# A change to a kernel

A Trainium2 kernel in raw Bass for eight cores. Each change is traced through the code before it is run; then its result is given, and at the end why.

## The inputs

From the reference program:

~~~python
D_MODEL = 1024
BATCH = 8
SEQ = 2048
DEPTH = 2
DEC_BATCH = 128
DEC_SEQ = 1
PAST_LEN = 16384
PAGE_SIZE = 128
N_MIXERS = 2
N_POOL_LAYERS = (DEPTH + N_MIXERS - 1) // N_MIXERS
N_CONV_LAYERS = DEPTH // N_MIXERS
POOL_WINDOWS = (2, 4, 8, 16)
N_POOL_GROUPS = len(POOL_WINDOWS)
POOL_GROUP = D_MODEL // N_POOL_GROUPS
POOL_STATE = max(POOL_WINDOWS) - 1
CONV_WIDTH = 3
CONV_STATE = CONV_WIDTH - 1
D_CONV = D_MODEL
D_FF = 4 * D_MODEL
N_MEM = 256
MEM_HEADS = 4
MEM_HEAD_DIM = D_MODEL // MEM_HEADS
EPS = 1e-6
kernel_name = "hybrid_pool_shortconv_memxattn_step"
def setup_inputs(seed: int = 0) -> dict:
    key = jax.random.key(seed)
    ks = jax.random.split(key, 24)
    f32 = jnp.float32
    nrm = lambda k, shape, s: jax.random.normal(k, shape, f32) * s
    gain = lambda k, shape: 1.0 + 0.05 * jax.random.normal(k, shape, f32)
    mem_shape = (DEPTH, DEC_BATCH, N_MEM, MEM_HEADS, MEM_HEAD_DIM)
    return {
        "x_prompt": nrm(ks[0], (BATCH, SEQ, D_MODEL), 1.0),
        "x_sample": nrm(ks[1], (DEC_BATCH, DEC_SEQ, D_MODEL), 1.0),
        "state_pool": nrm(ks[2], (N_POOL_LAYERS, DEC_BATCH, POOL_STATE, D_MODEL), 1.0),
        "state_conv": nrm(ks[3], (N_CONV_LAYERS, DEC_BATCH, CONV_STATE, D_CONV), 1.0),
        "cache_mem_k": nrm(ks[4], mem_shape, 1.0),
        "cache_mem_v": nrm(ks[5], mem_shape, 1.0),
        "mem_prompt": nrm(ks[6], (BATCH, N_MEM, D_MODEL), 1.0),
        "g_mix": gain(ks[7], (DEPTH, D_MODEL)),
        "g_attn": gain(ks[8], (DEPTH, D_MODEL)),
        "g_mem": gain(ks[9], (DEPTH, D_MODEL)),
        "g_ffn": gain(ks[10], (DEPTH, D_MODEL)),
        "g_final": gain(ks[11], (D_MODEL,)),
        "w_pool": nrm(ks[12], (N_POOL_LAYERS, N_POOL_GROUPS, POOL_GROUP, POOL_GROUP), POOL_GROUP ** -0.5),
        "pool_scale": 0.5 + 0.1 * jax.random.normal(ks[13], (N_POOL_LAYERS, D_MODEL), f32),
        "w_conv_in": nrm(ks[14], (N_CONV_LAYERS, D_MODEL, 3 * D_CONV), D_MODEL ** -0.5),
        "w_conv": nrm(ks[15], (N_CONV_LAYERS, CONV_WIDTH, D_CONV), CONV_WIDTH ** -0.5),
        "w_conv_out": nrm(ks[16], (N_CONV_LAYERS, D_CONV, D_MODEL), D_CONV ** -0.5),
        "w_q": nrm(ks[17], (DEPTH, D_MODEL, D_MODEL), D_MODEL ** -0.5),
        "w_kv": nrm(ks[18], (DEPTH, D_MODEL, 2 * D_MODEL), D_MODEL ** -0.5),
        "w_o": nrm(ks[19], (DEPTH, D_MODEL, D_MODEL), D_MODEL ** -0.5),
        "w_up": nrm(ks[20], (DEPTH, D_MODEL, D_FF), D_MODEL ** -0.5),
        "w_down": nrm(ks[21], (DEPTH, D_FF, D_MODEL), D_FF ** -0.5),
    }
~~~

## The kernel

This version passes the check below. Parts that the changes do not touch are left out, as marked.

~~~python
import contextlib
from bisect import bisect_right
import numpy as np
import concourse.bass as bass
import concourse.mybir as mybir
from concourse.bass_utils import run_bass_kernel_spmd
F32 = mybir.dt.float32
BF16 = mybir.dt.bfloat16
AF = mybir.ActivationFunctionType
ALU = mybir.AluOpType
AX = mybir.AxisListType
PE, ACT, DVE, POOL, SP = "pe", "act", "dve", "pool", "sp"
NCORES = 8
D = 1024
NCH = 8
SEQ = 2048
NS = 16
NTOK = SEQ + NS
NMEM = 256
EPS = 1e-6
PSB = 1 << 24
MEM_BYTES = 212736
TILES = [(0, 416, 416, 0), (416, 416, 416, 0), (832, 416, 416, 0), (1248, 416, 416, 0), (1664, 400, 384, 16)]
NT = len(TILES)
TW = 416
R_MIX, R_ATTN, R_MEM, R_FFN, R_FINAL, R_PSCALE, R_WCONV = 0, 2, 4, 6, 8, 9, 10
NGV = 13
NBC = 4 * 160 + 4 * 48
TAIL = 128
POOL_WINDOWS = (2, 4, 8, 16)
N_ATT_S = (7, 8)
class V:
    __slots__ = ("ap", "ivs", "excl")
    def __init__(self, ap, ivs, excl=False):
        self.ap, self.ivs, self.excl = ap, ivs, excl
class Op:
# ... lines 37 to 39 left out
    def __init__(self):
        self.w, self.rc, self.rd = None, {}, []
    def copy(self):
        s = Seg()
        s.w, s.rc, s.rd = self.w, dict(self.rc), list(self.rd)
        return s
class Tracker:
    def __init__(self):
        self.bounds = [0, 1 << 40]
        self.segs = [Seg()]
    def _split(self, x):
        i = bisect_right(self.bounds, x) - 1
        if self.bounds[i] == x:
            return i
        self.bounds.insert(i + 1, x)
        self.segs.insert(i + 1, self.segs[i].copy())
        return i + 1
    def access(self, lo, hi, op, write, deps):
        i = self._split(lo)
        j = self._split(hi)
        for s in self.segs[i:j]:
            if s.w is not None and not (write and (s.rc or s.rd)):
                deps.add(s.w)
            if write:
# ... lines 64 to 66 left out
            else:
                if op.kind == "d":
                    s.rd.append(op)
                else:
                    s.rc[op.eng] = op
class Prog:
    def __init__(self):
        self.q = {e: [] for e in (PE, ACT, DVE, POOL, SP)}
        self.tr = Tracker()
        self.chan_count = {}
        self.last = {}
    def add(self, eng, kind, fn, reads, writes, chan=None, after=()):
        op = Op()
        op.eng, op.kind, op.fn, op.chan = eng, kind, fn, chan
        op.idx = len(self.q[eng])
        op.sig, op.val = False, 0
        deps = set()
        for v in reads:
            for lo, hi in v.ivs:
                self.tr.access(lo, hi, op, v.excl, deps)
        for v in writes:
            for lo, hi in v.ivs:
                self.tr.access(lo, hi, op, True, deps)
        deps.update(after)
        deps.discard(op)
        cw, dw = {}, {}
        for d in deps:
            if d.kind == "d":
                dw[d.chan] = self.chan_count[d.chan] * 16
            else:
                if d.eng == eng and kind == "c" and eng == PE:
                    continue
                if d.eng not in cw or cw[d.eng].idx < d.idx:
                    cw[d.eng] = d
        for d in cw.values():
            d.sig = True
        op.cwaits = list(cw.values())
        op.dwaits = list(dw.items())
        if kind == "d":
            self.chan_count[chan] = self.chan_count.get(chan, 0) + 1
        self.q[eng].append(op)
        self.last[eng] = op
        return op
def _prod(xs):
    r = 1
    for x in xs:
        r *= x
    return r
def build_program():
    nc = bass.Bass("TRN2", target_bir_lowering=False)
    P = Prog()
    def din(name, shape):
        return nc.dram_tensor(name, list(shape), F32, kind="ExternalInput").ap()
    def dout(name, shape):
        return nc.dram_tensor(name, list(shape), F32, kind="ExternalOutput").ap()
    x_d = din("x", [SEQ, D])
    xs_d = din("xs", [NS, D])
    spool_d = din("spool", [NS * 15, D])
    sconv_d = din("sconv", [NS * 2, D])
    ck_d = din("ck", [2, NS, NMEM, D])
    cv_d = din("cv", [2, NS, NMEM, D])
    mem_d = din("mem", [NMEM, D])
    gv_d = din("gv", [NGV, D])
    ident_d = din("ident", [128, 128])
    bands_d = din("bands", [128, NBC])
    wpool_d = din("w_pool", [2, 128, D])
    wcin_d = din("w_conv_in", [D, 3 * D])
    wcout_d = din("w_conv_out", [D, D])
    wq_d = din("w_q", [2, D, D])
    wqT_d = din("w_qT", [2, D, D])
    wkv_d = din("w_kv", [2, D, 2 * D])
    wo_d = din("w_o", [2, D, D])
    wup_d = din("w_up", [2, D, 4 * D])
    wdn_d = din("w_down", [2, 4 * D, D])
    y_d = dout("y", [SEQ, D])
    ys_d = dout("ys", [NS, D])
    npp_d = dout("npp", [15, D])
    ncp_d = dout("ncp", [2, D])
    mk_d = dout("mk", [2, D, NMEM])
    mv_d = dout("mv", [2, D, NMEM])
    nps_d = dout("nps", [NS, 15, D])
    ncs_d = dout("ncs", [NS, 2, D])
    q_d = nc.dram_tensor("qrows", [2, NS, D], BF16, kind="Internal").ap()
    memn_d = nc.dram_tensor("memn1", [128, NCH * NMEM], BF16, kind="Internal").ap()
    es = contextlib.ExitStack()
    MEM = es.enter_context(nc.sbuf_tensor("MEM", [128, MEM_BYTES // 2], BF16))
    PS = es.enter_context(nc.psum_tensor("PS", [128, 8, 512], F32))
    def DV(ap):
        return V(ap, [])
    class T:
        def __init__(self, off, dt, shape):
            assert off % 4 == 0
            self.off, self.dt, self.shape = off, dt, tuple(shape)
            self.esz = 4 if dt == F32 else 2
            n = _prod(shape)
            self.nbytes = n * self.esz
            assert off + self.nbytes <= MEM_BYTES, (off, self.nbytes)
            base = MEM[:, off // 2: (off + self.nbytes) // 2]
            if dt == F32:
                base = base.bitcast(F32)
            if len(shape) == 2:
                base = base.rearrange("p (a b) -> p a b", a=shape[0])
            elif len(shape) == 3:
                base = base.rearrange("p (a b c) -> p a b c", a=shape[0], b=shape[1])
            self.ap = base
            st, s = [], 1
            for d in reversed(shape):
                st.append(s)
                s *= d
            self.strides = tuple(reversed(st))
        def __call__(self, *idx, p=None):
            idx = list(idx) + [slice(None)] * (len(self.shape) - len(idx))
            rng = []
            for i, d in zip(idx, self.shape):
                if isinstance(i, int):
                    rng.append((i, i + 1))
                else:
                    a = 0 if i.start is None else i.start
                    b = d if i.stop is None else i.stop
                    assert 0 <= a < b <= d, (idx, self.shape)
                    rng.append((a, b))
            key = (slice(None) if p is None else slice(p[0], p[1]),) + tuple(idx)
            ap = self.ap[key]
            k = len(self.shape)
            while k > 1 and rng[k - 1] == (0, self.shape[k - 1]):
                k -= 1
            ivs = []
            def rec(dim, base):
                if dim == k - 1:
                    a, b = rng[dim]
                    lo = base + a * self.strides[dim]
                    hi = base + b * self.strides[dim]
                    ivs.append((self.off + lo * self.esz, self.off + hi * self.esz))
                    return
                for i in range(rng[dim][0], rng[dim][1]):
                    rec(dim + 1, base + i * self.strides[dim])
            rec(0, 0)
            return V(ap, ivs)
    def sl(a, b):
        return slice(a, b)
    def PSv(bank, a, b, m=128):
        return V(PS[0:m, bank, a:b], [(PSB + bank * 2048, PSB + (bank + 1) * 2048)], excl=True)
    def PSr(bank, pat, m=128, **kw):
        return V(PS[0:m, bank, :].rearrange(pat, **kw), [(PSB + bank * 2048, PSB + (bank + 1) * 2048)], excl=True)
    def PSr2(bank):
        return V(PS[:, bank, 0:NCH * NS].rearrange("p (c b) -> p c b", c=NCH), PSv(bank, 0, 1).ivs, True)
    bank_ctr = [0]
    bank_mod = [7]
    def nxt():
        b = bank_ctr[0] % bank_mod[0]
        bank_ctr[0] += 1
        return b
    top = [0]
    def palloc(dt, shape):
        t = T(top[0], dt, shape)
        top[0] += (t.nbytes + 63) // 64 * 64
        return t
    X = palloc(F32, [NCH, NTOK])
    U3OFF = top[0]
    U3 = [palloc(BF16, [NCH, TW]) for _ in range(NT)]
    U3_BYTES = top[0] - U3OFF
    SLOT = [palloc(BF16, [NCH, D]) for _ in range(3)]
    IDF = palloc(F32, [128])
    IDB = palloc(BF16, [128])
    ONESB = palloc(BF16, [128])
    G = palloc(F32, [NCH, 16])
    HALO = palloc(F32, [NCH, 2])
    SS = palloc(F32, [4, 8])
    PBZ = [palloc(BF16, [8, NS]) for _ in range(2)]
    QS = palloc(BF16, [D])
    OB = T(QS.off, BF16, [256])
    RDS = palloc(F32, [1])
    OTS = palloc(BF16, [NCH, NS])
    SCR0 = top[0]
    SLOT += [palloc(BF16, [NCH, D]) for _ in range(2)]
    SCRB = top[0]
    SCR_BYTES = MEM_BYTES - SCR0
    class Scratch:
        def __init__(self, at=SCR0):
            self.top = at
        def alloc(self, dt, shape):
            t = T(self.top, dt, shape)
            self.top += (t.nbytes + 63) // 64 * 64
            assert self.top <= MEM_BYTES, ("scratch overflow", self.top - SCR0, SCR_BYTES)
            return t
    def mm(out, lhsT, rhs, start, stop):
        P.add(PE, "c", lambda e, o=out.ap, l=lhsT.ap, r=rhs.ap: e.matmul(out=o, lhsT=l, rhs=r, start=start, stop=stop),
              [lhsT, rhs], [out])
    def mmx(out, lhsT, rhs, start, stop, is_transpose=False):
        P.add(PE, "c", lambda e, o=out.ap, l=lhsT.ap, r=rhs.ap: e.matmul(out=o, lhsT=l, rhs=r, start=start, stop=stop,
                                                                   is_transpose=is_transpose, skip_group_check=True),
              [lhsT, rhs], [out])
    def tp(out, in_, ident):
        P.add(PE, "c", lambda e, o=out.ap, i=in_.ap, d=ident.ap: e.transpose(out=o, in_=i, identity=d), [in_, ident], [out])
    def dot(out, in0, in1, acc):
        P.add(DVE, "c", lambda e, o=out.ap, a=in0.ap, b=in1.ap, c=acc.ap: e.scalar_tensor_tensor(
            out=o, in0=a, scalar=1.0, in1=b, op0=ALU.mult, op1=ALU.mult, accum_out=c), [in0, in1], [acc])
    def sumsq(out, in_, acc):
        P.add(ACT, "c", lambda e, o=out.ap, i=in_.ap, a=acc.ap: e.activation(out=o, in_=i, func=AF.Square, accum_out=a), [in_], [out, acc])
    def recip(out, in_):
        P.add(DVE, "c", lambda e, o=out.ap, i=in_.ap: e.reciprocal(out=o, in_=i), [in_], [out])
    def act(out, in_, func, scale=1.0, bias=0.0):
        rd = [in_]
        sc = scale
        if isinstance(scale, V):
            rd.append(scale)
            sc = scale.ap
        P.add(ACT, "c", lambda e, o=out.ap, i=in_.ap: e.activation(out=o, in_=i, func=func, bias=bias, scale=sc), rd, [out])
    def stt(out, in0, scalar, in1, op0, op1, eng=DVE):
        rd = [in0, in1]
        sc = scalar
        if isinstance(scalar, V):
            rd.append(scalar)
            sc = scalar.ap
        P.add(eng, "c", lambda e, o=out.ap, a=in0.ap, b=in1.ap: e.scalar_tensor_tensor(out=o, in0=a, scalar=sc, in1=b, op0=op0, op1=op1),
              rd, [out])
    def tt(out, in0, in1, op, eng=DVE):
        P.add(eng, "c", lambda e, o=out.ap, a=in0.ap, b=in1.ap: e.tensor_tensor(out=o, in0=a, in1=b, op=op), [in0, in1], [out])
    def tsc(out, in0, s1, op0, eng=DVE):
        rd = [in0]
        sc = s1
        if isinstance(s1, V):
            rd.append(s1)
            sc = s1.ap
        P.add(eng, "c", lambda e, o=out.ap, a=in0.ap: e.tensor_scalar(out=o, in0=a, scalar1=sc, scalar2=None, op0=op0), rd, [out])
    def cp(out, in_, eng=DVE):
        if eng == ACT:
            P.add(ACT, "c", lambda e, o=out.ap, i=in_.ap: e.copy(out=o, in_=i), [in_], [out])
        else:
            P.add(eng, "c", lambda e, o=out.ap, i=in_.ap: e.tensor_copy(out=o, in_=i), [in_], [out])
    def red(out, in_, eng=DVE):
        P.add(eng, "c", lambda e, o=out.ap, i=in_.ap: e.tensor_reduce(out=o, in_=i, axis=AX.X, op=ALU.add), [in_], [out])
    def memset(out, val, eng=DVE):
        P.add(eng, "c", lambda e, o=out.ap: e.memset(o, val), [], [out])
    def dma(q, out, in_, chan, after=()):
        return P.add(q, "d", lambda e, o=out.ap, i=in_.ap: e.dma_start(out=o, in_=i), [in_], [out], chan=chan, after=after)
    evac_ctr = [0]
    def evac_eng():
        evac_ctr[0] += 1
        return ACT if evac_ctr[0] % 2 else DVE
    def wsrc_sq(ap2d):
        return ap2d.rearrange("(kc p) e -> p kc e", p=128)
# ... lines 309 to 321 left out
    slot_of = {}
    slot_free = list(range(len(SLOT)))
    def claim(name, at=None):
        i = slot_free.pop(0) if at is None else at
        if at is not None:
            slot_free.remove(at)
        slot_of[name] = i
        return SLOT[i]
    def free(*names):
        for name in names:
            slot_free.append(slot_of.pop(name))
    USLOT = [T(U3OFF + i * NCH * D * 2, BF16, [NCH, D]) for i in range(2)]
    def load_u(name, i):
        dma(POOL, USLOT[i](), DV(wsrc_sq(wsrc[name])), f"wu{i}")
        return USLOT[i]
    def load(name, at=None):
        t = claim(name, at)
        dma(POOL, t(), DV(wsrc_sq(wsrc[name])), f"w{slot_of[name]}")
    pieces = []
    def load_slowly(name):
        pieces.extend((name, kc) for kc in range(NCH))
    def trickle():
        if pieces:
            name, kc = pieces.pop(0)
            if kc == 0:
                claim(name)
            dma(POOL, W(name)(kc), DV(wsrc_sq(wsrc[name])[:, kc, :]), f"w{slot_of[name]}")
    def W(name):
        return SLOT[slot_of[name]]
    dma(SP, IDF(), DV(ident_d), "ci")
    memset(ONESB(), 1.0)
    memset(HALO(), 0.0)
    BUF = [T(SCRB + i * NCH * TW * 2, BF16, [NCH, TW]) for i in range(4)]
    def norm_a(ti, U, n=None, parts=1):
        c0 = TILES[ti][0]
        n = n or TILES[ti][1]
        w = NCH // parts
        for a in range(0, NCH, w):
            act(U(sl(a, a + w), sl(0, n)), X(sl(a, a + w), sl(c0, c0 + n)), AF.Square)
    def norm_b(ti, grow, U, RSTD, n=None):
        norm_r(ti, U, RSTD, n)
        norm_s(ti, grow, U, RSTD, n)
    def norm_p(ti, U, RSTD, n=None):
        n = n or TILES[ti][1]
        bk = nxt()
        for i in range(2):
            for h in range(4):
                mmx(V(PS[32 * h:32 * h + 32, bk, 0:n], PSv(bk, 0, 1).ivs, True), ONESB(sl(0, 32)), U(4 * i + h, sl(0, n)), i == 0, i == 1)
        hi, lo = [T(RSTD.off + i * n * 2, BF16, [n]) for i in range(2)]
        cp(hi(), PSv(bk, 0, n), eng=ACT)
        tt(lo(), PSv(bk, 0, n), hi(), ALU.subtract)
    def norm_r(ti, U, RSTD, n=None):
        n = n or TILES[ti][1]
        bk = nxt()
        for i in range(2):
            mm(PSv(bk, 0, n), ONESB(), T(RSTD.off + i * n * 2, BF16, [n])(), i == 0, i == 1)
        act(PSv(bk, 0, n), PSv(bk, 0, n), AF.Ln, scale=1.0 / (32 * D), bias=EPS)
        act(RSTD(sl(0, n)), PSv(bk, 0, n), AF.Exp, scale=-0.5)
    def norm_s(ti, grow, U, RSTD, n=None, cs=range(NCH)):
        c0 = TILES[ti][0]
        n = n or TILES[ti][1]
        for c in cs:
            stt(U(c, sl(0, n)), X(c, sl(c0, c0 + n)), G(c, sl(grow, grow + 1)), RSTD(sl(0, n)), ALU.mult, ALU.mult)
    spill = []
    late = []
    def project(Wt, memn, dst, st, od, k, chan):
        bk = nxt()
        for j in range(2):
            c = 2 * k + j
            for kc in range(NCH):
                mm(PSv(bk, j * NMEM, (j + 1) * NMEM), Wt(kc, sl(c * 128, (c + 1) * 128)), memn(kc), kc == 0, kc == NCH - 1)
        cp(st(), PSv(bk, 0, 2 * NMEM), eng=ACT)
        cp(dst, V(st.ap.rearrange("p (j n) -> p j n", j=2), st().ivs), eng=DVE)
        dma(SP, DV(od[2 * k * 128:(2 * k + 2) * 128, :].rearrange("(j p) n -> p j n", p=128)),
            V(st.ap.rearrange("p (j n) -> p j n", j=2), st().ivs), chan)
    def prelude():
        bank_mod[0] = 8
        su = Scratch(U3OFF)
        MEMN = su.alloc(BF16, [NCH, NMEM])
        SQJ = su.alloc(BF16, [D])
        TR = su.alloc(BF16, [NCH, NMEM])
        ST = [su.alloc(F32, [512]) for _ in range(3)]
        PLB = [su.alloc(BF16, [NCH, 128]) for _ in range(2)]
        WQT = [su.alloc(BF16, [NCH, 128]) for _ in range(2)]
        UTM = [su.alloc(BF16, [D]) for _ in range(2)]
        assert su.top <= U3OFF + U3_BYTES - TW * 4
        GV2 = T(ST[0].off, F32, [D])
        b1, b3 = Scratch(BUF[1].off), Scratch(BUF[3].off)
        XSR, UCB = b1.alloc(F32, [D]), b1.alloc(BF16, [D])
        UF = T(BUF[2].off, F32, [D])
        SCB = T(BUF[3].off, F32, [4, 256])
        STB = [b3.alloc(BF16, [D]) for _ in range(2)]
        UTM += [b3.alloc(BF16, [D]), T(BUF[2].off + UF.nbytes, BF16, [D])]
        PLS = b3.alloc(BF16, [NCH, NS])
        assert b3.top <= BUF[3].off + BUF[3].nbytes and b1.top <= BUF[1].off + BUF[1].nbytes
        STAT = T(SCRB + 4 * NCH * TW * 2, F32, [3, 20])
        SK, SQ_, SV, SO, SQK = [claim(nm) for nm in ("wk0", "wq0", "wv0", "wo0", "wqk0")]
        sv = Scratch(SV.off)
        XB = [sv.alloc(F32, [D]) for _ in range(4)]
        XB = XB[0:2] + [T(BUF[i].off, F32, [D]) for i in range(3)] + XB[2:4]
        NXB = len(XB)
        so = Scratch(SO.off)
        BANDS = so.alloc(BF16, [NBC])
        WP = so.alloc(BF16, [2, 4, 256])
        WPS = so.alloc(BF16, [2, 4, 256])
        GBC = so.alloc(F32, [D])
        MEMN1 = T(GBC.off, BF16, [NCH, NMEM])
        sk = Scratch(SQK.off)
        MR = [sk.alloc(F32, [D]) for _ in range(2)]
        WPF = [sk.alloc(F32, [4, 256]) for _ in range(2)]
        def st_(row, i, p=None):
            return STAT(row, sl(i, i + 1), p=p)
        def xrow(tb):
            return XB[tb % NXB]()
        def xload(tb):
            dma(SP, xrow(tb), DV(x_d[tb * 128:(tb + 1) * 128, :]), f"x{tb % NXB}")
        def rstd(i, p=None):
            act(st_(1, i, p), st_(0, i, p), AF.Ln, scale=1.0 / D, bias=EPS)
            act(st_(2, i, p), st_(1, i, p), AF.Exp, scale=-0.5)
        memset(STAT(), 1.0)
        act(st_(0, 19), st_(0, 18), AF.Exp)
        xload(0)
        dma(SP, GV2(p=(0, NGV)), DV(gv_d), "c")
        xload(1)
        dma(POOL, BANDS(), DV(bands_d), "wp")
        for cc in range(2):
            dma(POOL, WPF[cc](), DV(wpool_d[cc].rearrange("p (g e) -> p g e", g=4)), "wpf")
        dma(POOL, SCB(), DV(gv_d[R_PSCALE:R_PSCALE + 1, :].broadcast_to([128, D])), "wpf")
        xload(2)
        xload(3)
        for nb in range(2):
            dma(SP, MR[nb](), DV(mem_d[nb * 128:(nb + 1) * 128, :]), "mr")
        for tb in range(4, NXB):
            xload(tb)
        cp(IDB(), IDF())
        def gains():
            bk = nxt()
            for c in range(NCH):
                tp(PSv(bk, c * 16, c * 16 + NGV), GV2(sl(c * 128, (c + 1) * 128), p=(0, NGV)), V(IDF.ap[0:NGV, 0:NGV], IDF().ivs))
            cp(G(sl(0, NCH), sl(0, NGV)), V(PS[:, bk, 0:128].rearrange("p (c r) -> p c r", c=NCH)[:, :, 0:NGV], PSv(bk, 0, 1).ivs, True))
        def poolw():
            for cc in range(2):
                for g in range(4):
                    stt(WP(cc, g), WPF[cc](g), G(2 * g + cc, sl(R_MIX, R_MIX + 1)), SCB(g), ALU.mult, ALU.mult)
        def weights():
            dma(POOL, SK(), DV(wsrc_sq(wsrc["wk0"])), f"w{slot_of['wk0']}", after=(P.last[ACT],))
        def poolws():
            for cc in range(2):
                tt(WPS(cc), WPF[cc](), SCB(), ALU.mult, eng=POOL)
            dma(POOL, SQ_(), DV(wsrc_sq(wsrc["wq0"])), f"w{slot_of['wq0']}")
            for i in range(2):
                dma(POOL, STB[i](p=(0, 120)), DV(spool_d[i * 120:(i + 1) * 120, :]), "stb")
        def stA(tb):
            u = UTM[tb % 4]
            sumsq(u(), xrow(tb), st_(0, tb))
            rstd(tb)
            tsc(u(), xrow(tb), st_(2, tb), ALU.mult)
        def last_rows():
            tb = 15
            pr = (96, 128)
            stt(UF(p=pr), XB[tb % NXB](p=pr), st_(2, tb, pr), GBC(p=pr), ALU.mult, ALU.mult)
            dma(SP, DV(npp_d), UF(p=(113, 128)), "uf")
        def stB(tb):
            bks = [nxt(), nxt()]
# ... lines 486 to 522 left out
        def mem_stats():
            for nb in range(2):
                sumsq(SQJ(), MR[nb](), st_(0, 16 + nb))
                rstd(16 + nb)
                tsc(MR[nb](), MR[nb](), st_(2, 16 + nb), ALU.mult)
# ... lines 528 to 544 left out
        def kv(name, od, k):
            i = st_ctr[0] % 3
            st_ctr[0] += 1
            project(W(name), MEMN, TR(sl(2 * k, 2 * k + 2)), ST[i], od[0], k, f"rst{i}")
# ... lines 549 to 640 left out
        late.extend(lambda k=k: kv("wv0", mv_d, k) for k in range(4))
        late.extend(lambda h=h, nb=nb: foldv(h, nb) for h in range(4) for nb in range(2))
    RSTDE = T(U3OFF + U3_BYTES - TW * 4, F32, [TW])
    RSTDQ = T(QS.off, F32, [TW])
    SEQS = [[0, 4, 1, 2, 3]] * 2
    def first_norm(l, RSTD):
        norm_b(SEQS[l][0], R_ATTN + l, BUF[0], RSTD)
    def kv1_fill():
        TRK = T(BUF[1].off, BF16, [NCH, NMEM])
        TRV = [T(BUF[1].off + TRK.nbytes, BF16, [4, NMEM]), T(QS.off, BF16, [4, NMEM])]
        assert TRK.nbytes + TRV[0].nbytes <= BUF[1].nbytes
        mem = {}
        items = []
        def begin():
            load("wk1")
            s = Scratch(claim("kvx").off)
            mem["n"] = s.alloc(BF16, [NCH, NMEM])
            mem["st"] = [s.alloc(F32, [512]) for _ in range(2)]
            n = mem["n"]
            dma(SP, V(n.ap.rearrange("p c n -> p (c n)"), n().ivs), DV(memn_d), "memn", after=tuple(spill))
        def kv(name, od, dst, k):
            project(W(name), mem["n"], dst[k // 2](sl(k % 2 * 2, k % 2 * 2 + 2)), mem["st"][k % 2], od[1], k, f"kst{k % 2}")
        def foldk(dc):
            for hp in range(2):
                bk = nxt()
                for hh in range(2):
                    for j in range(2):
                        c = 4 * hp + 2 * hh + j
                        mm(PSv(bk, hh * 256, (hh + 1) * 256), W("wqT1")(c, sl(dc * 128, (dc + 1) * 128)), TRK(c), j == 0, j == 1)
                cp(W("wqk1")(dc, sl(hp * 512, (hp + 1) * 512)), PSv(bk, 0, 512), eng=evac_eng())
        def foldv(h, nb):
            for half in range(2):
                bk = nxt()
                for j in range(2):
                    c = 2 * h + j
                    mm(PSv(bk, 0, 512), TRV[c // 4](c % 4, sl(nb * 128, (nb + 1) * 128)),
                       W("wo1")(c, sl(half * 512, (half + 1) * 512)), j == 0, j == 1)
                cp(W("vwo1")(2 * h + nb, sl(half * 512, (half + 1) * 512)), PSv(bk, 0, 512), eng=evac_eng())
        def swap(old, new):
            free(old)
            load(new)
        def need_slot(fn):
            fn.need = True
            return fn
        trk = [T(TRK.off + hf * 4 * NMEM * 2, BF16, [4, NMEM]) for hf in range(2)]
        items.append(begin)
        items += [None] * 7
        items += [lambda k=k: kv("wk1", mk_d, trk, k) for k in range(4)]
        items.append(lambda: swap("wk1", "wv1"))
        items += [None] * 6
        items += [lambda k=k: kv("wv1", mv_d, TRV, k) for k in range(4)]
        items.append(lambda: swap("wv1", "wqT1"))
        items += [None] * 3
        def mid_k():
            free("kvx")
            claim("wqk1")
        items.append(mid_k)
        items += [None] * 4
        items += [lambda dc=dc: foldk(dc) for dc in range(NCH)]
        items.append(lambda: swap("wqT1", "wo1"))
        items.append(need_slot(lambda: claim("vwo1")))
        items += [None] * 4
        items += [lambda h=h, nb=nb: foldv(h, nb) for h in range(4) for nb in range(2)]
        items.append(lambda: swap("wo1", "cin_b"))
        return items
    conv = {}
    CUT = [BUF[1], BUF[0]]
    def conv_nA(ti):
        norm_a(ti, CUT[ti % 2], parts=2)
    def conv_nP(ti):
        norm_p(ti, CUT[ti % 2], RSTDQ)
    def conv_nB(ti):
        norm_b(ti, R_MIX + 1, CUT[ti % 2], RSTDQ)
    def conv_begin():
        bank_mod[0] = 8
# ... lines 716 to 725 left out
    def conv_state():
        STG, SCT = conv["stg"], conv["sct"]
        dma(SP, STG(p=(0, 32)), DV(sconv_d), "stg0")
        dma(SP, DV(ncs_d[:, 0, :]), DV(sconv_d.rearrange("(b j) d -> b j d", j=2)[:, 1, :]), "d2d")
    def conv_state2():
        STG, SCT = conv["stg"], conv["sct"]
        bk = nxt()
        for c in range(NCH):
            tp(PSv(bk, c * 32, (c + 1) * 32), STG(sl(c * 128, (c + 1) * 128), p=(0, 32)), V(IDF.ap[0:32, 0:32], IDF().ivs))
        cp(SCT(), V(PS[:, bk, 0:256].rearrange("p (c b j) -> p c b j", c=NCH, b=NS), PSv(bk, 0, 1).ivs, True))
    def conv_in(ti, mid):
        c0, n, npmt, ns = TILES[ti]
        last = ti == NT - 1
        ut, gate = CUT[ti % 2], conv["gate"][ti % 2]
        CH, GC, ACC, SCT = conv["ch"], conv["gc"], conv["acc"], conv["sct"]
# ... lines 741 to 764 left out
    def conv_out(ti):
        c0, n, npmt, ns = TILES[ti]
        Wco, gate = W("cout"), conv["gate"][ti % 2]
        for ec in range(NCH):
            bk = nxt()
            for kc in range(NCH):
                mm(PSv(bk, 0, n), Wco(kc, sl(ec * 128, (ec + 1) * 128)), gate(kc, sl(0, n)), kc == 0, kc == NCH - 1)
            tt(X(ec, sl(c0, c0 + n)), PSv(bk, 0, n), X(ec, sl(c0, c0 + n)), ALU.add)
    def conv_phase():
        conv_begin()
        for ti in range(NT):
            def mid(c, ti=ti):
                if c == 0 and ti:
                    conv_out(ti - 1)
                if ti == 0 and c == 2:
                    conv_state()
                if ti == 1 and c == 1:
                    conv_state2()
                if c == 1 and ti == NT - 1:
                    norm_a(SEQS[1][0], BUF[0], parts=2)
                if c == 2 and 0 < ti < NT - 1:
                    conv_nA(ti + 1)
                if c == (0 if ti == 0 else 2 if ti == NT - 1 else 3):
                    if ti == NT - 1:
                        norm_p(SEQS[1][0], BUF[0], RSTDQ)
                    else:
                        conv_nP(ti + 1)
                if c == (2 if ti == 0 else 3 if ti == NT - 1 else 5):
                    first_norm(1, RSTDQ) if ti == NT - 1 else conv_nB(ti + 1)
            conv_in(ti, mid)
        free("cin_b")
        load("wq1")
    def conv_tail():
        conv_out(NT - 1)
        free("cout")
        load_slowly("up1_0")
    def conv_tail2():
        STG, NCV = conv["stg"], conv["nc"]
# ... lines 803 to 807 left out
        dma(SP, DV(ncp_d), STG(p=(0, 2)), "stg0")
# ... lines 809 to 811 left out
    def attn_phase(l, fill=()):
        bank_ctr[0] = bank_ctr[0] % 8 % 7
        bank_mod[0] = 7
        su = Scratch(U3OFF)
        KSU = [su.alloc(F32, [D]) for _ in range(4)]
        VSU = [su.alloc(BF16, [2, 4, 258]) for _ in range(2)]
        RD = [su.alloc(F32, [TW]) for _ in range(2)]
        RSTD = T(RSTDE.off, F32, [TW])
        assert su.top <= RSTD.off
        WQK, VWO = W(f"wqk{l}"), W(f"vwo{l}")
        KSA = [T(WQK.off + i * 4096, F32, [D]) for i in range(4)]
        qst = []
        QBU = [T(QS.off, BF16, [D]), T(U3OFF + 4 * 4096 + 2 * 4160 + 2 * TW * 4, BF16, [D])]
        assert QBU[1].off + QBU[1].nbytes <= RSTDE.off and su.top <= QBU[1].off
        QBA = [QBU[0], T(VWO.off + 2 * 4160, BF16, [D])]
        VSA = [T(VWO.off + i * 4160, BF16, [2, 4, 258]) for i in range(2)]
        WOS = T(WQK.off, BF16, [NCH, D])
        s2 = Scratch(SCRB)
        BT = [s2.alloc(BF16, [NCH, TW]) for _ in range(2)]
        PT = [s2.alloc(BF16, [NCH, TW]) for _ in range(2)]
        RSTDM = T(BT[0].off, F32, [TW])
        R = [T(BT[0].off + (i + 1) * TW * 4, F32, [TW]) for i in range(3)]
        H = [PT[1], PT[0]]
        HS = s2.alloc(BF16, [NCH, NS])
# ... lines 836 to 838 left out
        OBK = 7
        def stage(b):
            return (KSU, VSU, "u") if b < n_att else (KSA, VSA, "a")
        def N2a(k):
            norm_a(seq[k], BT[k % 2])
        def N2p(k):
            norm_p(seq[k], BT[k % 2], RSTD)
        def N2b(k):
            norm_b(seq[k], R_ATTN + l, BT[k % 2], RSTD)
# ... lines 848 to 888 left out
        def SDK(b):
            KS, _, nm = stage(b)
            for x in range(2):
                i = (2 * b + x) % 4
                dma(SP, KS[i](), DV(ck_d[l, b, x * 128:(x + 1) * 128, :]), f"k{nm}{i}")
        def SDQ(b):
            dma(SP, (QBU if b < n_att else QBA)[b % 2](), DV(q_d[l, b:b + 1, :].broadcast_to([128, D])), f"qb{b % 2}", after=tuple(qst))
        def SDV(b):
            _, VS, nm = stage(b)
            v = VS[b % 2]
            for x in range(2):
                memset(v(x, sl(0, 4), sl(256, 257)), 1.0, eng=POOL)
                dma(POOL, v(x, sl(0, 4), sl(0, 256)), DV(cv_d[l, b, x * 128:(x + 1) * 128, :].rearrange("p (h e) -> p h e", h=4)), f"v{nm}{b % 2}")
        def SA(b):
            KS, _, _ = stage(b)
# ... lines 904 to 909 left out
        def SE(b):
            act(PBZ[b % 2](sl(0, 8), b), SS(b % 4), AF.Exp, scale=1.0 / 16.0)
        def SB(b):
            _, VS, _ = stage(b)
            for x in range(2):
                for h in range(4):
                    mmx(V(PS[32 * h:32 * h + NS, OBK, 0:257], PSv(OBK, 0, 1).ivs, True), PBZ[b % 2](x * 4 + h),
                        VS[b % 2](x, h, sl(0, 257)), b == 0 and x == 0, b == NS - 1 and x == 1)
# ... lines 918 to 926 left out
        def fin_a():
            for h in range(4):
                p = (32 * h, 32 * h + NS)
                pv = lambda a, b_: V(PS[p[0]:p[1], OBK, a:b_], PSv(OBK, 0, 1).ivs, True)
                recip(RDS(p=p), pv(256, 257))
                tsc(OB(p=p), pv(0, 256), RDS(p=p), ALU.mult)
# ... lines 933 to 941 left out
        XSM = X(sl(0, NCH), sl(SEQ, NTOK))
        def small(Wt, rhs):
            bk = nxt()
            for ec in range(NCH):
                for kc in range(NCH):
                    mm(PSv(bk, ec * NS, (ec + 1) * NS), Wt(kc, sl(ec * 128, (ec + 1) * 128)), rhs(kc), kc == 0, kc == NCH - 1)
            return bk
        def fin_c():
            tt(XSM, PSr2(small(WOS, OTS)), XSM, ALU.add)
            act(HS(), XSM, AF.Square)
# ... lines 952 to 961 left out
        def mini_a():
            bk = small(W(f"up{l}_0"), lambda kc: U4(kc, sl(npm, npm + NS)))
            r = R[0](sl(0, NCH * NS))
            act(r, PSv(bk, 0, NCH * NS), AF.Relu)
            tt(HS(), V(R[0].ap[:, 0:NCH * NS].rearrange("p (c b) -> p c b", c=NCH), r.ivs),
               V(R[0].ap[:, 0:NCH * NS].rearrange("p (c b) -> p c b", c=NCH), r.ivs), ALU.mult)
        def mini_b():
            tt(XSM, PSr2(small(W(f"dn{l}_0"), HS)), XSM, ALU.add)
        rc = [0]
        def N3a(ti):
            norm_a(ti, BT[1] if ti == 0 else U3[ti], TILES[ti][2])
        def N3p(ti):
            norm_p(ti, BT[1] if ti == 0 else U3[ti], RSTDM if ti > 1 else RSTD, TILES[ti][2])
        def N3b(ti):
            norm_b(ti, R_FFN + l, BT[1] if ti == 0 else U3[ti], RSTDM if ti > 1 else RSTD, TILES[ti][2])
        def stA(q, ti, j, mid=None):
# ... lines 978 to 995 left out
        def stB(q, ti, j, mid=None, cols=None):
# ... lines 997 to 1011 left out
        def pre_of(b, first):
            return (lambda: SE(b - 1)) if b > first else None
        todo = [(pre_of(b, 0), lambda b=b: sample(b)) for b in range(n_att)]
        todo.append((pre_of(n_att, 0), lambda: SB(n_att - 1)))
        def step():
            if todo:
                todo.pop(0)[1]()
        def pre():
            if todo and todo[0][0] is not None:
                todo[0][0]()
        for k in range(NT):
            def mid_s(m, k=k):
                if m % 2 and k:
                    trickle()
                if l == 0 and (k == 1 or k == 0 and m > 3):
                    late.pop(0)()
                if k == 0:
# ... lines 1029 to 1056 left out
            if l == 0 and k == 1:
# ... lines 1058 to 1060 left out
                SDV(0)
            if k + 2 < NT:
                N2a(k + 2)
            elif k + 2 == NT:
                N3a(0)
            if k > 0:
                def mid_k(ec, k=k, den3=den3):
# ... lines 1068 to 1073 left out
                    if ec == 3:
                        step()
                    if k < NT - 1:
                        if ec == 4:
                            N2p(k + 2) if k + 2 < NT else N3p(0)
                        if ec == 7:
                            N2b(k + 2) if k + 2 < NT else N3b(0)
                O(k - 1, mid_k)
        SDK(n_att)
        def mid_o(ec):
# ... lines 1084 to 1093 left out
            if ec == 6:
                N3b(1)
        O(NT - 1, mid_o)
        assert not todo and not pieces
        SDV(n_att)
        SDQ(n_att)
        yield
        todo = [(pre_of(b, n_att), lambda b=b: sample(b)) for b in range(n_att, NS)]
        def last_k():
            SB(NS - 1)
            free(f"vwo{l}")
            load(f"dn{l}_1")
            dma(POOL, WOS(), DV(wsrc_sq(wo_d[l])), "wos")
            if l == 0:
                dma(SP, DV(nps_d[:, 0:14, :]), DV(spool_d.rearrange("(b j) d -> b j d", j=15)[:, 1:15, :]), "d2d")
        def settle():
            mini_b()
            free(f"wqk{l}", f"up{l}_0", f"dn{l}_0")
            load(f"up{l}_2")
        todo.append((pre_of(NS, n_att), last_k))
        todo += [(None, f) for f in (fin_a, fin_b, fin_c, fin_n, mini_a, settle)]
        items = [(q, ti) for q in range(4) for ti in range(NT)]
        def mid_m(c):
            if c == 1:
                pre()
            if c == 3:
                step()
            if (c in (1, 4, 6) or l == 1 and c == 3 and len(fill) > 2) and not todo and fill:
                f = fill[0]
                if not (hasattr(f, "need") and not slot_free):
                    fill.pop(0)
                    if f is not None:
                        f()
        stA(0, 0, 0, mid_m)
        cp(U3[0](), BT[1]())
        for j, (q, ti) in enumerate(items):
            if q == 0 and ti + 2 < NT:
                N3a(ti + 2)
            if j + 1 < len(items):
                q1, t1 = items[j + 1]
                stA(q1, t1, j + 1, mid_m)
                if t1 == NT - 1 and q1:
                    free(f"up{l}_{q1}")
                    if q1 < 3:
                        load(f"dn{l}_{q1 + 1}")
            nrm = q == 0 and ti + 2 < NT
            if nrm:
                N3p(ti + 2)
            yield ("A", j)
            if l == 1 and j == len(items) - 1:
                stB(q, ti, j, mid_m, (TAIL, n_last))
                yield ("T", j)
                stB(q, ti, j, mid_m, (0, TAIL))
            else:
                stB(q, ti, j, lambda c: (N3b(ti + 2) if nrm and c == 1 else None, mid_m(c)))
            if ti == NT - 1 and q:
                free(f"dn{l}_{q}")
                if q < 2:
                    load(f"up{l}_{q + 2}")
            yield (q, ti)
        assert not todo and (l == 1 or not fill)
    def finish_phase():
        FB = claim("final")
        sa = Scratch(FB.off)
        STG = [sa.alloc(F32, [D]) for _ in range(2)]
        GB = sa.alloc(F32, [D])
        SQT = sa.alloc(BF16, [D])
        SSs = sa.alloc(F32, [2, 4])
        dma(SP, GB(), DV(gv_d[R_FINAL:R_FINAL + 1, :].broadcast_to([128, D])), "gb")
        ctr = [0]
        def final_block(a, b):
            m = b - a
            if bank_ctr[0] % bank_mod[0] == bank_mod[0] - 1:
                bank_ctr[0] += 1
            b0 = nxt()
            b1 = nxt()
            for c in range(NCH):
                tp(PSv(b0 + c // 4, (c % 4) * 128, (c % 4 + 1) * 128, m=m), X(c, sl(a, b)), IDF())
            k = ctr[0] % 2
            ctr[0] += 1
            st = STG[k]
            rows = V(PS[0:m, b0:b0 + 2, :].rearrange("p a b -> p (a b)"), PSv(b0, 0, 1).ivs + PSv(b1, 0, 1).ivs, True)
            ss = lambda i: SSs(k, sl(i, i + 1), p=(0, m))
            sumsq(SQT(p=(0, m)), rows, ss(0))
            act(ss(1), ss(0), AF.Ln, scale=1.0 / D, bias=EPS)
            act(ss(2), ss(1), AF.Exp, scale=-0.5)
            stt(st(p=(0, m)), rows, ss(2), GB(p=(0, m)), ALU.mult, ALU.mult)
            dma(SP, DV(ys_d if a >= SEQ else y_d[a:b, :]), st(p=(0, m)), f"stg{k}")
        return final_block
    prelude()
    for at in attn_phase(0, kv1_fill()):
        if at == ("A", 16):
            conv["cin_c"] = load_u("cin_c", 0)
        if at == ("A", 18):
            conv["cin_h"] = load_u("cin_h", 1)
            load("cout")
            conv_nA(1)
        if at == (3, 2):
            conv_nA(0)
        if at == ("A", 18):
            conv_nP(0)
        if at == (3, 3):
            conv_nB(0)
    conv_phase()
    done = [0]
    fill = []
    def ready(upto, final_block):
        while done[0] < NTOK and (min(done[0] + 128, SEQ) if done[0] < SEQ else NTOK) <= upto:
            b = min(done[0] + 128, SEQ) if done[0] < SEQ else NTOK
            fill.append(lambda a=done[0], b=b: final_block(a, b))
            done[0] = b
    final_block = None
    for at in attn_phase(1, fill):
        if at == (2, NT - 1):
            final_block = finish_phase()
        elif at == (3, NT - 1):
            fill.append(lambda: final_block(done[0], done[0] + TAIL))
        elif at and at[0] == 3:
            ready(TILES[at[1]][0] + TILES[at[1]][1], final_block)
        elif at and at[0] == "T":
            t0 = TILES[NT - 1][0]
            assert done[0] == t0
            done[0] += TAIL
            ready(NTOK, final_block)
            done[0] = t0
    for f in fill:
        f()
    sems = {e: es.enter_context(nc.semaphore(f"s_{e}")) for e in (PE, ACT, DVE, POOL)}
    chans = {c: es.enter_context(nc.semaphore(f"c_{c}")) for c in P.chan_count}
    for e in (PE, ACT, DVE, POOL, SP):
        cnt = 0
        for op in P.q[e]:
            if op.kind == "c" and op.sig:
                cnt += 1
            op.val = cnt
    def emit(name, e):
        known = {}
        for op in P.q[name]:
            for d in op.cwaits:
                key = ("e", d.eng)
                if known.get(key, 0) < d.val:
                    e.wait_ge(sems[d.eng], d.val)
                    known[key] = d.val
            for ch, val in op.dwaits:
                key = ("c", ch)
                if known.get(key, 0) < val:
                    e.wait_ge(chans[ch], val)
                    known[key] = val
            ins = op.fn(e)
            if op.kind == "d":
                ins.then_inc(chans[op.chan], 16)
            elif op.sig:
                ins.then_inc(sems[name], 1)
        if name == SP:
            for ch, cnt in P.chan_count.items():
                if known.get(("c", ch), 0) < cnt * 16:
                    e.wait_ge(chans[ch], cnt * 16)
    with nc.Block() as block:
        @block.tensor
        def _(e):
            emit(PE, e)
        @block.scalar
        def _(e):
            emit(ACT, e)
        @block.vector
        def _(e):
            emit(DVE, e)
        @block.gpsimd
        def _(e):
            emit(POOL, e)
        @block.sync
        def _(e):
            emit(SP, e)
    es.close()
    stats = {k: len(v) for k, v in P.q.items()}
    return nc, stats
_CACHE = {}
def _make_bands():
    out = np.zeros((128, NBC), np.float32)
    tp_ = np.arange(128)[:, None]
    t = np.arange(128)[None, :]
    for wi, w in enumerate(POOL_WINDOWS):
        inwin = (t - tp_ >= 0) & (t - tp_ < w)
        eye = (t == tp_).astype(np.float32)
        b0 = wi * 160
        out[:, b0:b0 + 128] = inwin / float(w) - eye
        out[:, b0 + 128:b0 + 144] = (((128 + t - tp_) < w) / float(w))[:, 0:16]
        cnt = np.minimum(t + 1, w).astype(np.float32)
        out[:, b0 + 144:b0 + 160] = (inwin / cnt - eye)[:, 0:16]
        sb = 640 + wi * 48
        for bl in range(8):
# ... lines 1285 to 1291 left out
def kernel(x_prompt, x_sample, state_pool, state_conv, cache_mem_k, cache_mem_v, mem_prompt,
           g_mix, g_attn, g_mem, g_ffn, g_final, w_pool, pool_scale,
           w_conv_in, w_conv, w_conv_out, w_q, w_kv, w_o, w_up, w_down):
    f = lambda a: np.ascontiguousarray(np.asarray(a, dtype=np.float32))
    if "nc" not in _CACHE:
        _CACHE["nc"] = build_program()[0]
    nc = _CACHE["nc"]
    x_prompt, x_sample, state_pool, state_conv = f(x_prompt), f(x_sample), f(state_pool), f(state_conv)
    cache_mem_k, cache_mem_v, mem_prompt = f(cache_mem_k), f(cache_mem_v), f(mem_prompt)
    gv = f(np.concatenate([f(g_mix), f(g_attn), f(g_mem), f(g_ffn), f(g_final)[None, :], f(pool_scale), f(w_conv)[0]], axis=0))
    assert gv.shape == (NGV, D)
    shared = {
        "gv": gv, "ident": np.eye(128, dtype=np.float32), "bands": _make_bands(),
        "w_pool": f(f(w_pool)[0].reshape(4, 2, 128, 256).transpose(1, 2, 0, 3).reshape(2, 128, D)), "w_conv_in": f(w_conv_in)[0], "w_conv_out": f(w_conv_out)[0],
        "w_q": f(w_q), "w_qT": f(np.swapaxes(np.asarray(w_q), 1, 2)), "w_kv": f(w_kv), "w_o": f(w_o), "w_up": f(w_up), "w_down": f(w_down),
    }
    in_maps = []
    for b in range(NCORES):
        s0, s1 = b * NS, (b + 1) * NS
        m = dict(shared)
        m["x"] = x_prompt[b]
        m["xs"] = f(x_sample[s0:s1, 0, :])
        m["spool"] = f(state_pool[0, s0:s1].reshape(NS * 15, D))
        m["sconv"] = f(state_conv[0, s0:s1].reshape(NS * 2, D))
        m["ck"] = f(cache_mem_k[:, s0:s1].reshape(2, NS, NMEM, D))
        m["cv"] = f(cache_mem_v[:, s0:s1].reshape(2, NS, NMEM, D))
        m["mem"] = mem_prompt[b]
        in_maps.append(m)
    res = run_bass_kernel_spmd(nc, in_maps, core_ids=list(range(NCORES)))
    rs = res.results
    g = lambda k: [np.asarray(r[k], dtype=np.float32) for r in rs]
    y_prompt = np.stack(g("y"), 0)
    y_sample = np.concatenate(g("ys"), 0).reshape(NCORES * NS, 1, D)
    new_pool_prompt = np.stack(g("npp"), 0)[None]
    new_conv_prompt = np.stack(g("ncp"), 0)[None]
    mem_k_prompt = np.ascontiguousarray(np.stack(g("mk"), 1).transpose(0, 1, 3, 2)).reshape(2, NCORES, NMEM, 4, 256)
    mem_v_prompt = np.ascontiguousarray(np.stack(g("mv"), 1).transpose(0, 1, 3, 2)).reshape(2, NCORES, NMEM, 4, 256)
    new_pool_sample = np.concatenate(g("nps"), 0)[None]
    new_conv_sample = np.concatenate(g("ncs"), 0)[None]
    return (y_prompt, y_sample, new_pool_prompt, new_conv_prompt, mem_k_prompt, mem_v_prompt,
            new_pool_sample, new_conv_sample)
~~~

## The check

Each version is built for the chip and then run in the instruction-level simulator with its race detector on. The run must end, and the outputs must be finite and agree with the reference within bounds. A version can fail by a data race, a semaphore race, a deadlock, NaN or inf, wrong values, a read of memory that it has not written, or a refusal by the build. The simulator fills memory that was never written with NaN and refuses most reads of bytes that still belong to an earlier tile.

## Change 1, to the kernel above

~~~diff
--- before.py
+++ after.py
@@ -138,8 +138,8 @@
     wo_d = din("w_o", [2, D, D])
     wup_d = din("w_up", [2, D, 4 * D])
     wdn_d = din("w_down", [2, 4 * D, D])
-    y_d = dout("y", [SEQ, D])
-    ys_d = dout("ys", [NS, D])
+    y_d = dout("y", [D, SEQ])
+    ys_d = dout("ys", [D, NS])
     npp_d = dout("npp", [15, D])
     ncp_d = dout("ncp", [2, D])
     mk_d = dout("mk", [2, D, NMEM])
@@ -384,6 +384,7 @@
             stt(U(c, sl(0, n)), X(c, sl(c0, c0 + n)), G(c, sl(grow, grow + 1)), RSTD(sl(0, n)), ALU.mult, ALU.mult)
     spill = []
     late = []
+    pace = []
     def project(Wt, memn, dst, st, od, k, chan):
         bk = nxt()
         for j in range(2):
@@ -1118,7 +1119,7 @@
                 pre()
             if c == 3:
                 step()
-            if (c in (1, 4, 6) or l == 1 and c == 3 and len(fill) > 2) and not todo and fill:
+            if (c in (1, 4, 6) or pace or l == 1 and c == 3 and len(fill) > 2) and not todo and fill:
                 f = fill[0]
                 if not (hasattr(f, "need") and not slot_free):
                     fill.pop(0)
@@ -1153,33 +1154,57 @@
             yield (q, ti)
         assert not todo and (l == 1 or not fill)
     def finish_phase():
-        FB = claim("final")
-        sa = Scratch(FB.off)
-        STG = [sa.alloc(F32, [D]) for _ in range(2)]
-        GB = sa.alloc(F32, [D])
-        SQT = sa.alloc(BF16, [D])
-        SSs = sa.alloc(F32, [2, 4])
-        dma(SP, GB(), DV(gv_d[R_FINAL:R_FINAL + 1, :].broadcast_to([128, D])), "gb")
+        OUT, RST = [], []
+        for i in range(2):
+            o = claim(f"final{i}").off
+            OUT.append(T(o, F32, [NCH, TW]))
+            RST.append(T(o + OUT[i].nbytes, F32, [TW]))
         ctr = [0]
-        def final_block(a, b):
-            m = b - a
-            if bank_ctr[0] % bank_mod[0] == bank_mod[0] - 1:
-                bank_ctr[0] += 1
-            b0 = nxt()
-            b1 = nxt()
-            for c in range(NCH):
-                tp(PSv(b0 + c // 4, (c % 4) * 128, (c % 4 + 1) * 128, m=m), X(c, sl(a, b)), IDF())
+        def store(a, b, out, c0, c1):
+            m = min(b, SEQ)
+            for o_d, u0, u1, o0 in ((y_d, a, m, 0), (ys_d, max(a, SEQ) - SEQ, b - SEQ, max(a, SEQ))):
+                if u1 > u0:
+                    w = out(sl(c0, c1), sl(max(o0 - a, 0), max(o0 - a, 0) + u1 - u0))
+                    dma(SP, DV(o_d.rearrange("(c p) t -> p c t", p=128)[:, c0:c1, u0:u1]), w, f"out{ctr[0] % 2}")
+        def block(a, b, SQ, onpool=()):
+            n = b - a
             k = ctr[0] % 2
             ctr[0] += 1
-            st = STG[k]
-            rows = V(PS[0:m, b0:b0 + 2, :].rearrange("p a b -> p (a b)"), PSv(b0, 0, 1).ivs + PSv(b1, 0, 1).ivs, True)
-            ss = lambda i: SSs(k, sl(i, i + 1), p=(0, m))
-            sumsq(SQT(p=(0, m)), rows, ss(0))
-            act(ss(1), ss(0), AF.Ln, scale=1.0 / D, bias=EPS)
-            act(ss(2), ss(1), AF.Exp, scale=-0.5)
-            stt(st(p=(0, m)), rows, ss(2), GB(p=(0, m)), ALU.mult, ALU.mult)
-            dma(SP, DV(ys_d if a >= SEQ else y_d[a:b, :]), st(p=(0, m)), f"stg{k}")
-        return final_block
+            RS = RST[k]
+            out = OUT[k] if n == TW else T(OUT[k].off, F32, [NCH, n])
+            def sq(c0, c1):
+                act(SQ(sl(c0, c1)), X(sl(c0, c1), sl(a, b)), AF.Square)
+            def scale(cs):
+                for c in cs:
+                    stt(out(c), X(c, sl(a, b)), G(c, sl(R_FINAL, R_FINAL + 1)), RS(sl(0, n)), ALU.mult, ALU.mult,
+                        eng=POOL if c in onpool else DVE)
+                for c in cs[::2]:
+                    store(a, b, out, c, c + 2)
+            return sq, lambda: norm_p(0, SQ, RS, n), lambda: norm_r(0, SQ, RS, n), scale, RS
+        def tile(ti):
+            a, n = TILES[ti][0], TILES[ti][1]
+            sq, p, r, scale, _ = block(a, a + n, U3[ti], onpool=(2, 3, 6, 7) if ti == NT - 2 else ())
+            its = [lambda: sq(0, 4), lambda: sq(4, 8)]
+            if ti == NT - 2:
+                return its + [None, None, p, None, r, None, lambda: scale((0, 1, 2, 3)), lambda: scale((4, 5, 6, 7))]
+            return its + [p, r] + [lambda c=c: scale((c, c + 1)) for c in range(0, NCH, 2)]
+        def rest():
+            t0, n = TILES[NT - 1][0], TILES[NT - 1][1]
+            SQ = T(U3[NT - 1].off, BF16, [NCH, n - TAIL])
+            sq, p, r, scale, _ = block(t0 + TAIL, t0 + n, SQ, onpool=(3, 6, 7))
+            return [lambda: sq(0, 4), lambda: sq(4, 8), None, p], [r, lambda: scale(range(NCH))]
+        def last():
+            t0 = TILES[NT - 1][0]
+            SQ = T(U3[NT - 1].off + NCH * (TILES[NT - 1][1] - TAIL) * 2, BF16, [NCH, TAIL])
+            sq, _, _, scale, RS = block(t0, t0 + TAIL, SQ, onpool=(3, 5, 7))
+            def stat():
+                bk = nxt()
+                for c in range(NCH):
+                    mm(PSv(bk, 0, TAIL), ONESB(), SQ(c), c == 0, c == NCH - 1)
+                act(PSv(bk, 0, TAIL), PSv(bk, 0, TAIL), AF.Ln, scale=1.0 / D, bias=EPS)
+                act(RS(sl(0, TAIL)), PSv(bk, 0, TAIL), AF.Exp, scale=-0.5)
+            return sq, stat, scale
+        return tile, rest, last
     prelude()
     for at in attn_phase(0, kv1_fill()):
         if at == ("A", 16):
@@ -1195,29 +1220,28 @@
         if at == (3, 3):
             conv_nB(0)
     conv_phase()
-    done = [0]
     fill = []
-    def ready(upto, final_block):
-        while done[0] < NTOK and (min(done[0] + 128, SEQ) if done[0] < SEQ else NTOK) <= upto:
-            b = min(done[0] + 128, SEQ) if done[0] < SEQ else NTOK
-            fill.append(lambda a=done[0], b=b: final_block(a, b))
-            done[0] = b
-    final_block = None
+    after = []
     for at in attn_phase(1, fill):
         if at == (2, NT - 1):
-            final_block = finish_phase()
-        elif at == (3, NT - 1):
-            fill.append(lambda: final_block(done[0], done[0] + TAIL))
-        elif at and at[0] == 3:
-            ready(TILES[at[1]][0] + TILES[at[1]][1], final_block)
+            f_tile, f_rest, f_last = finish_phase()
+        elif at and at[0] == "A" and at[1] == 4 * NT - 1:
+            pace.append(1)
         elif at and at[0] == "T":
-            t0 = TILES[NT - 1][0]
-            assert done[0] == t0
-            done[0] += TAIL
-            ready(NTOK, final_block)
-            done[0] = t0
+            now, after = f_rest()
+            fill.extend(now)
+        elif at and at[0] == 3 and at[1] < NT - 1:
+            fill.extend(f_tile(at[1]))
     for f in fill:
-        f()
+        if f is not None:
+            f()
+    f_sq, f_stat, f_scale = f_last()
+    f_sq(0, 6)
+    f_sq(6, 8)
+    after[0]()
+    f_stat()
+    after[1]()
+    f_scale(range(NCH))
     sems = {e: es.enter_context(nc.semaphore(f"s_{e}")) for e in (PE, ACT, DVE, POOL)}
     chans = {c: es.enter_context(nc.semaphore(f"c_{c}")) for c in P.chan_count}
     for e in (PE, ACT, DVE, POOL, SP):
@@ -1320,8 +1344,8 @@
     res = run_bass_kernel_spmd(nc, in_maps, core_ids=list(range(NCORES)))
     rs = res.results
     g = lambda k: [np.asarray(r[k], dtype=np.float32) for r in rs]
-    y_prompt = np.stack(g("y"), 0)
-    y_sample = np.concatenate(g("ys"), 0).reshape(NCORES * NS, 1, D)
+    y_prompt = np.ascontiguousarray(np.stack(g("y"), 0).transpose(0, 2, 1))
+    y_sample = np.ascontiguousarray(np.stack(g("ys"), 0).transpose(0, 2, 1)).reshape(NCORES * NS, 1, D)
     new_pool_prompt = np.stack(g("npp"), 0)[None]
     new_conv_prompt = np.stack(g("ncp"), 0)[None]
     mem_k_prompt = np.ascontiguousarray(np.stack(g("mk"), 1).transpose(0, 1, 3, 2)).reshape(2, NCORES, NMEM, 4, 256)
~~~

### Trace

1. Hunks in order.
- `y_d`, `ys_d` become `[D, SEQ]` and `[D, NS]`.
- A new list `pace` is added. It widens the `mid_m` condition so that a fill item can run at every c.
- `finish_phase` now claims two slots, `final0` and `final1`. Each holds an F32 `[8, 416]` output and an F32 `[416]` RST. It reuses `norm_p`/`norm_r`, puts some `stt` on POOL, and stores on channels `out0`/`out1` by `ctr[0] % 2`.
- The driver drops `ready`/`done`, fills per tile, and runs the last block after the fill list.
- The host transposes `y` and `ys` back.

2. Slots. Can two be claimed at `(2, NT-1)`? There are five slots. `last_k` swaps vwo for dn_1. `settle` frees wqk, up_0 and dn_0 and loads up_2, leaving dn_1, up_1 and up_2 held. `stA(1,4)` swaps up_1 for dn_2. The end of (1,4) swaps dn_1 for up_3. `stA(2,4)` swaps up_2 for dn_3. The end of (2,4) frees dn_2 without a load (`if q < 2`). Held: up_3 and dn_3, so three are free and two claims succeed. Nothing loads after that, since `if q1 < 3` blocks it.

3. Bytes in a slot. 8·416·4 = 13312, plus 416·4 = 1664, gives 14976, below the slot's 8·1024·2 = 16384. RST starts at +13312, a multiple of 4. The `hi`/`lo` pair in `norm_p` takes 2·n·2 ≤ 1664 bytes, so it fits RST, with offsets 832 and 544 multiples of 4.

4. Squares buffer. Does `U3[ti]` still feed an up matmul? `(3, ti)` is yielded after `stB(3,ti)`, and `stA(3,ti)` is traced one item earlier, so tile ti's normalised input is spent. For the last tile, "T" comes after `stA(3,4)`. The rest SQ takes 8·272·2 = 4352 bytes from the start of U3[4], and the last SQ 8·128·2 = 2048 from +4352. The end, 6400, is inside 6656. They do not overlap. RSTDE begins at +4992 there, but no norm of layer 1 reads it any more. `access` orders remaining byte overlaps; it is partly left out.

5. Statistics. `norm_p` multiplies 32 columns of ones per quadrant h by chunks h and h+4. `norm_r` then sums 128 rows, giving 32 times the sum, and uses `1/(32*D)`. `stat` uses full ones over eight chunks with `1/D`. Both agree with the mean of squares. `G(c, 8:9)` is the final gain per channel, since `gains()` writes all 13 rows into G and R_FINAL is 8. X is channel-major, as `norm_s` already treats it. RS is written by the Exp before any scale: for a tile the list order is p, r, scale; for rest, p is in the fill and r is `after[0]`; for last, `f_stat()` precedes `f_scale`.

6. Is RS or OUT reused too early? Blocks are created in order tile0..tile3, rest, last, so k = 0,1,0,1,0,1. Rest (k 0) and last (k 1) interleave on different RS and OUT. Tile 3 has k 1, and its scales are in the fill list drained before `f_last()` runs. Tile 2 (k 0) is ahead of rest in the same list. Every reuse follows in program order, and `P.add` gives the waits.

7. Channels. `store` uses the live `ctr[0]`, not k, so can a wait be met by the wrong increments? A wait takes `self.chan_count[d.chan] * 16`, every store issued so far on that channel. The skill's DMA page warns that two transfers in flight on one semaphore mislead only waits below the full total; what matters is whether a later store can be issued before the wait is met. The number of `mid` calls in `stA`/`stB` is left out. With eight values of c per call, the eight items of tile 0 drain before tile 1 is created: c = 1,3,4,6 in both, the `len(fill) > 2` test still true at three in the second. Tile 0 stores on out1, four stores, 64. Tile 1 stores on out0, 64. Tile 2's first stt waits out1 ≥ 64; its store is after that stt; the next waits 80, with the following store again behind it. No later store can arrive first.

8. Tile 3 and POOL. Its ten items meet `pace` in the first `stB`; eight run, and the two scales fall after "T", where ctr is 5, so its stores go on out1. Its stt on OUT[1], on DVE and POOL, wait for tile 1's out0 ≥ 64. Nothing is added to out0 meanwhile. If instead the scales ran before "T", store (0,2) would go to out0 while POOL waits out0 ≥ 64; but that store waits for DVE stt 0 and 1, which waited the same 64, so POOL's value is already complete. Either schedule holds.

9. Rest and last. After `f_last()` ctr is 6, so both store on out0. Rest's OUT[0] depends on tile 2's stores, out1 at (4+4+4)·16 = 192; last's OUT[1] on tile 3's, also out1 at 192. No further out1 store exists. Only SP's closing wait reads out0, for the total.

10. POOL operands. `stt(..., eng=POOL)` takes X, G, RS and out, all SBUF; the skill's PSUM page bars GpSimd from PSUM only, and that is respected. Whether this particular scalar-tensor-tensor form builds on POOL, the Trainium skill does not say. `stt` already carried an `eng` argument. Cross-engine order comes from `cwaits`, and POOL's own dependencies are not skipped (only PE's are). Store (2,4) in rest waits both DVE for c=2 and POOL for c=3.

11. Ranges. Tiles 0..3: `ys` has u1 = b−2048 < 0, no store; y gets [0,416) up to [1248,1664). Rest: a=1792, b=2064: y 1792..2048 from columns 0..256; ys 0..16 from 256..272. Last: 1664..1792 to y. All 2048 and 16 columns are covered once, for each pair of chunks. `cs[::2]` gives 0,2,4,6 for the range and (c,) for pairs. The host's `transpose(0, 2, 1)` restores rows.

12. Driver. `None` items are skipped both in `mid_m` and in the final loop; `hasattr(None, "need")` is false. At "T" the columns from TAIL on are done, the point where the former code also read them; the TAIL columns are read only after the generator ends. PSUM banks come from `nxt` modulo 7, and OBK 7 is no longer open.

13. Weighing: no fault found on any printed line. The riskiest new access is the reuse of OUT with a channel that drifts from its buffer; `dw[d.chan] = self.chan_count[d.chan] * 16` with stores behind their stt closes it. The remaining doubt is the POOL form of stt and the hidden mid counts. The forecast is a pass.

Verdict before the run: it passes the check (chance of passing: 86 in 100).

### Result

The version was refused by the build.

~~~text
ValueError: I-17354: Engine Pool is invalid for TensorScalarPtr instruction. Must be DVE. A scalar_tensor_tensor runs only on the Vector engine (DVE), and the compiler refuses the program. Use nc.vector.scalar_tensor_tensor
  line 1285, in build_program: @block.gpsimd
  line 1287, in _: emit(POOL, e)
  line 1266, in emit: ins = op.fn(e)
  line 281, in <lambda>: P.add(eng, "c", lambda e, o=out.ap, a=in0.ap, b=in1.ap: e.scalar_tensor_tensor(out=o, in0=a, scalar=sc, in1=b, op0=op0, op1=op1),
~~~

## Trying a fix

The message says that the instruction behind `scalar_tensor_tensor`, named TensorScalarPtr, is invalid on engine Pool and must run on DVE. Its line 281 is the `P.add` in `stt`; lines 1285, 1287 and 1266 are the emission of POOL's queue. The op got there through `eng=POOL if c in onpool else DVE`, which change 1 added in `scale`, for chunks 2, 3, 6, 7 of tile 3, 3, 6, 7 of the rest and 3, 5, 7 of the last block. Step 10 left this form in doubt. A repair has to give those chunks X times gain times RS in forms each engine takes. Emptying `onpool` would drop POOL's share. `poolws` already runs `tensor_tensor` on POOL, and `stA` runs `tsc` with a per-partition scalar on DVE. No other printed call sends `stt` to POOL.

~~~diff
--- before.py
+++ after.py
@@ -1177,6 +1177,9 @@
             def scale(cs):
                 for c in cs:
-                    stt(out(c), X(c, sl(a, b)), G(c, sl(R_FINAL, R_FINAL + 1)), RS(sl(0, n)), ALU.mult, ALU.mult,
-                        eng=POOL if c in onpool else DVE)
+                    if c in onpool:
+                        tsc(out(c), X(c, sl(a, b)), G(c, sl(R_FINAL, R_FINAL + 1)), ALU.mult)
+                        tt(out(c), out(c), RS(sl(0, n)), ALU.mult, eng=POOL)
+                    else:
+                        stt(out(c), X(c, sl(a, b)), G(c, sl(R_FINAL, R_FINAL + 1)), RS(sl(0, n)), ALU.mult, ALU.mult)
                 for c in cs[::2]:
                     store(a, b, out, c, c + 2)
~~~

POOL now receives only `tensor_tensor`, a form it already runs here. The DVE gain write waits for the earlier stores of OUT, POOL's product waits for DVE, and the store waits for POOL, so the channel counts keep their order and no bytes are added. The product order is unchanged. The new risk is the in-place POOL product; the larger one is that the build refusal hid a later fault in banks, timing of fill items or left-out lines. Chance of passing: 87 in 100.

The patched version passed the check.

The run confirms that with `tsc` on DVE and `tt` on POOL the build accepts the program and the check passes; the patched version was not run on a chip. The patch cures the fault for the check. POOL keeps one product for each `onpool` chunk, but DVE still issues an instruction there and POOL waits for it, so part of the offload is given up. The `eng` parameter of `stt`, now unused in the printed calls, could be removed.

## Why change 1 failed

The rule comes from the message: a `scalar_tensor_tensor` belongs on DVE alone. `P.add` only stores the lambda, so nothing tests the engine until `ins = op.fn(e)`. Before the change the default `eng=DVE` protected every printed `stt` call, in `norm_s`, `poolw`, `last_rows` and `final_block`. The change sets ten such instructions on the Pool queue: four for tile 3, three for `rest` and three for `last`.

On a chip. The build refuses this version, so no program exists and nothing reaches a chip.

The trace in hindsight. Step 10 went wrong. It found the right operands and engine, left open whether the form builds on POOL, and then leaned on "`stt` already carried an `eng` argument". A parameter is no evidence that any caller used it.

The printed calls would have shown the gap. No printed `stt` before the change passes `eng`, while the printed Pool arithmetic, in `poolws`, goes through `tt(..., eng=POOL)`. The PSUM page cited there bars GpSimd from PSUM; it grants no instruction, so SBUF operands alone did not make the call legal.

Step 13 wrote "no fault found on any printed line", which was false: the `stt` call in `scale` with `eng=POOL` is printed. It kept the point only as a remaining doubt and ranked the reuse of `OUT` above it. The space in steps 3 and 4 and the channel counts in step 9 recount correctly, and the patched version, which leaves them as they were, passes.

To carry over. When a change first passes another engine to a helper such as `stt`, check that this instruction exists on that engine. An `eng` parameter no printed caller sets, or operands in a memory the engine can reach, do not show it: `scalar_tensor_tensor` builds only on DVE.
